# The last expert range: where the sparse-row sum, its addition to the residual and the final squares sit in the PE, DVE and ACT programs

A Trainium2 kernel in raw Bass, reviewed for correctness before it was run.

## The reference

~~~python
import math
import jax, jax.numpy as jnp
from jax import lax
import numpy as np
D_MODEL = 2048
BATCH = 1
SEQ = 256
DEPTH = 1
HEAD_DIM = 128
N_HEADS = D_MODEL // HEAD_DIM
N_HEADS_SB = N_HEADS // 2
N_HEADS_DIL = N_HEADS - N_HEADS_SB
D_SB = N_HEADS_SB * HEAD_DIM
D_DIL = N_HEADS_DIL * HEAD_DIM
QKV_WIDTH = 3 * (D_SB + D_DIL)
DILATED_BRANCHES = ((128, 1), (512, 4), (2048, 16))
QUERY_BLOCK = 128
D_FF = 5504
CONV_WIDTH = 3
ROPE_THETA = 10000.0
RMS_EPS = 1e-6
def rmsnorm(x, gain):
    xf = x.astype(jnp.float32)
    y = xf * lax.rsqrt(jnp.mean(xf * xf, axis=-1, keepdims=True) + RMS_EPS)
    return (y * gain.astype(jnp.float32)).astype(x.dtype)
def head_rmsnorm(o, gain):
    H, Dh = o.shape[1], o.shape[3]
    of = o.astype(jnp.float32)
    y = of * lax.rsqrt(jnp.mean(of * of, axis=-1, keepdims=True) + RMS_EPS)
    return (y * gain.astype(jnp.float32).reshape(1, H, 1, Dh)).astype(o.dtype)
def apply_rope(x):
    S, Dh = x.shape[2], x.shape[3]
    inv_freq = ROPE_THETA ** (-jnp.arange(0, Dh, 2, dtype=jnp.float32) / Dh)
    ang = jnp.arange(S, dtype=jnp.float32)[:, None] * inv_freq[None, :]
    cos, sin = jnp.cos(ang), jnp.sin(ang)
    x1, x2 = jnp.split(x.astype(jnp.float32), 2, axis=-1)
    out = jnp.concatenate([x1 * cos - x2 * sin, x2 * cos + x1 * sin], axis=-1)
    return out.astype(x.dtype)
def to_heads(t, n_heads):
    B, S, _ = t.shape
    return t.reshape(B, S, n_heads, HEAD_DIM).transpose(0, 2, 1, 3)
def stick_breaking_attention(q, k, v):
    S, Dh = q.shape[2], q.shape[3]
    scale = Dh ** -0.5
    outs = []
    for blk in range(S // QUERY_BLOCK):
        q0 = blk * QUERY_BLOCK
        n_keys = q0 + QUERY_BLOCK
        q_blk = q[:, :, q0:n_keys]
        k_pre, v_pre = k[:, :, :n_keys], v[:, :, :n_keys]
        z = jnp.einsum('bhqd,bhkd->bhqk', q_blk, k_pre).astype(jnp.float32) * scale
        q_pos = q0 + jnp.arange(QUERY_BLOCK)
        k_pos = jnp.arange(n_keys)
        causal = k_pos[None, :] < q_pos[:, None]
        log_beta = jax.nn.log_sigmoid(z)
        log_keep = jnp.where(causal, jax.nn.log_sigmoid(-z), 0.0)
        log_remain = lax.cumsum(log_keep, axis=3, reverse=True) - log_keep
        a = jnp.where(causal, jnp.exp(log_beta + log_remain), 0.0)
        outs.append(jnp.einsum('bhqk,bhkd->bhqd', a.astype(v.dtype), v_pre))
    return jnp.concatenate(outs, axis=2)
def dilated_branch(q, k, v, window, dilation):
    B, H, S, Dh = q.shape
    n_back = window // dilation
    QB = QUERY_BLOCK
    L = S // dilation
    n_blocks = -(-L // QB)
    Lp = n_blocks * QB
    scale = Dh ** -0.5
    def to_sub(t):
        return t.reshape(B, H, L, dilation, Dh).transpose(0, 1, 3, 2, 4)
    qs = jnp.pad(to_sub(q), ((0, 0), (0, 0), (0, 0), (0, Lp - L), (0, 0)))
    pad_kv = ((0, 0), (0, 0), (0, 0), (QB, Lp - L), (0, 0))
    ks = jnp.pad(to_sub(k), pad_kv)
    vs = jnp.pad(to_sub(v), pad_kv)
    qb = qs.reshape(B, H, dilation, n_blocks, QB, Dh)
    def band(t):
        prev = t[:, :, :, :Lp].reshape(B, H, dilation, n_blocks, QB, Dh)
        cur = t[:, :, :, QB:QB + Lp].reshape(B, H, dilation, n_blocks, QB, Dh)
        return jnp.concatenate([prev, cur], axis=4)
    kb, vb = band(ks), band(vs)
    s = jnp.einsum('bhrnqd,bhrnkd->bhrnqk', qb, kb).astype(jnp.float32) * scale
    q_idx = jnp.arange(n_blocks)[:, None] * QB + jnp.arange(QB)[None, :]
    k_idx = jnp.arange(n_blocks)[:, None] * QB - QB + jnp.arange(2 * QB)[None, :]
    dist = q_idx[:, :, None] - k_idx[:, None, :]
    valid = (dist >= 0) & (dist <= n_back) & (k_idx[:, None, :] >= 0)
    s = jnp.where(valid, s, -jnp.inf)
    m = jnp.max(s, axis=-1, keepdims=True)
    p = jnp.exp(s - m)
    den = jnp.sum(p, axis=-1, keepdims=True)
    out = jnp.einsum('bhrnqk,bhrnkd->bhrnqd', p.astype(v.dtype), vb).astype(jnp.float32) / den
    lse = (m + jnp.log(den))[..., 0]
    out = out.reshape(B, H, dilation, Lp, Dh)[:, :, :, :L]
    out = out.transpose(0, 1, 3, 2, 4).reshape(B, H, S, Dh)
    lse = lse.reshape(B, H, dilation, Lp)[:, :, :, :L].transpose(0, 1, 3, 2).reshape(B, H, S)
    return out, lse
def dilated_attention(q, k, v):
    outs, lses = [], []
    for window, dilation in DILATED_BRANCHES:
        o, l = dilated_branch(q, k, v, window, dilation)
        outs.append(o)
        lses.append(l)
    w = jax.nn.softmax(jnp.stack(lses, axis=0), axis=0)
    out = jnp.sum(w[..., None] * jnp.stack(outs, axis=0), axis=0)
    return out.astype(q.dtype)
def conv_geglu_ffn(h, w_up, conv_w, conv_b, w_down):
    S = h.shape[1]
    u = jnp.einsum('bsd,df->bsf', h, w_up)
    up = jnp.pad(u, ((0, 0), (CONV_WIDTH - 1, 0), (0, 0)))
    u = sum(up[:, j:j + S] * conv_w[j] for j in range(CONV_WIDTH)) + conv_b
    gate, val = jnp.split(u, 2, axis=-1)
    y = jax.nn.gelu(gate, approximate=True) * val
    return jnp.einsum('bsf,fd->bsd', y, w_down)
def first_inputs(seed: int = 0) -> dict:
    key = jax.random.key(seed)
    ks = jax.random.split(key, 16)
    f32 = jnp.float32
    def gain(k, n):
        return 1.0 + 0.05 * jax.random.normal(k, (DEPTH, n), f32)
    return {
        'x': jax.random.normal(ks[0], (BATCH, SEQ, D_MODEL), f32),
        'pre_mix_gain': gain(ks[1], D_MODEL),
        'post_mix_gain': gain(ks[2], D_MODEL),
        'pre_ffn_gain': gain(ks[3], D_MODEL),
        'post_ffn_gain': gain(ks[4], D_MODEL),
        'w_in': jax.random.normal(ks[5], (DEPTH, D_MODEL, QKV_WIDTH), f32) * D_MODEL ** -0.5,
        'sb_out_gain': gain(ks[6], D_SB),
        'dil_out_gain': gain(ks[7], D_DIL),
        'w_out': jax.random.normal(ks[8], (DEPTH, D_SB + D_DIL, D_MODEL), f32) * (D_SB + D_DIL) ** -0.5,
        'w_up': jax.random.normal(ks[9], (DEPTH, D_MODEL, 2 * D_FF), f32) * D_MODEL ** -0.5,
        'conv_w': jax.random.normal(ks[10], (DEPTH, CONV_WIDTH, 2 * D_FF), f32) * CONV_WIDTH ** -0.5,
        'conv_b': 0.02 * jax.random.normal(ks[11], (DEPTH, 2 * D_FF), f32),
        'w_down': jax.random.normal(ks[12], (DEPTH, D_FF, D_MODEL), f32) * D_FF ** -0.5,
    }
def first_block(x, pre_mix_gain, post_mix_gain, pre_ffn_gain, post_ffn_gain, w_in,
              sb_out_gain, dil_out_gain, w_out, w_up, conv_w, conv_b, w_down):
    splits = [D_SB, 2 * D_SB, 3 * D_SB, 3 * D_SB + D_DIL, 3 * D_SB + 2 * D_DIL]
    for layer in range(DEPTH):
        h = rmsnorm(x, pre_mix_gain[layer])
        proj = jnp.einsum('bsd,de->bse', h, w_in[layer])
        q_sb, k_sb, v_sb, q_dl, k_dl, v_dl = jnp.split(proj, splits, axis=-1)
        o_sb = stick_breaking_attention(to_heads(q_sb, N_HEADS_SB), to_heads(k_sb, N_HEADS_SB),
                                        to_heads(v_sb, N_HEADS_SB))
        o_dl = dilated_attention(apply_rope(to_heads(q_dl, N_HEADS_DIL)),
                                 apply_rope(to_heads(k_dl, N_HEADS_DIL)),
                                 to_heads(v_dl, N_HEADS_DIL))
        o_sb = head_rmsnorm(o_sb, sb_out_gain[layer])
        o_dl = head_rmsnorm(o_dl, dil_out_gain[layer])
        B, _, S, _ = o_sb.shape
        mixed = jnp.concatenate([o_sb.transpose(0, 2, 1, 3).reshape(B, S, D_SB),
                                 o_dl.transpose(0, 2, 1, 3).reshape(B, S, D_DIL)], axis=-1)
        mix_out = jnp.einsum('bse,ed->bsd', mixed, w_out[layer])
        x = x + rmsnorm(mix_out, post_mix_gain[layer])
        h = rmsnorm(x, pre_ffn_gain[layer])
        f = conv_geglu_ffn(h, w_up[layer], conv_w[layer], conv_b[layer], w_down[layer])
        x = x + rmsnorm(f, post_ffn_gain[layer])
    return x
MIX_WIDTH = D_MODEL
LRU_WIDTH = MIX_WIDTH // 2
GMLP_WIDTH = MIX_WIDTH - LRU_WIDTH
IN_WIDTH = 2 * LRU_WIDTH + 2 * GMLP_WIDTH
LRU_HEADS = 8
LRU_HEAD_DIM = LRU_WIDTH // LRU_HEADS
CONV_WIDTH_2 = 4
CONV_LEFT = 2
LRU_C = 8.0
GMLP_HEADS = 8
GMLP_HEAD_DIM = GMLP_WIDTH // GMLP_HEADS
CHUNK = 128
PEER_HEADS = 8
PEER_KEYS = 128
PEER_EXPERTS = PEER_KEYS * PEER_KEYS
PEER_TOPK = 16
PEER_QDIM = 256
PEER_HALF = PEER_QDIM // 2
PEER_BLOCK = 128
EPS = 1e-6
def rms_norm(x, g):
    xf = x.astype(jnp.float32)
    y = xf * lax.rsqrt(jnp.mean(xf * xf, axis=-1, keepdims=True) + EPS)
    return (y * g.astype(jnp.float32)).astype(x.dtype)
def layer_norm(x, g, b):
    xf = x.astype(jnp.float32)
    mu = jnp.mean(xf, axis=-1, keepdims=True)
    xc = xf - mu
    y = xc * lax.rsqrt(jnp.mean(xc * xc, axis=-1, keepdims=True) + EPS)
    return (y * g.astype(jnp.float32) + b.astype(jnp.float32)).astype(x.dtype)
def centred_depthwise_conv(x, w, b):
    S = x.shape[1]
    xp = jnp.pad(x, ((0, 0), (CONV_LEFT, CONV_WIDTH_2 - 1 - CONV_LEFT), (0, 0)))
    y = b + xp[:, 0:S] * w[0]
    for k in range(1, CONV_WIDTH_2):
        y = y + xp[:, k:k + S] * w[k]
    return y
def _recurrence_combine(left, right):
    a_l, b_l = left
    a_r, b_r = right
    return a_l * a_r, a_r * b_l + b_r
def rglru(x, w_a, b_a, w_x, b_x, lam, reverse):
    B, S, _ = x.shape
    xh = x.reshape(B, S, LRU_HEADS, LRU_HEAD_DIM)
    r = jax.nn.sigmoid(jnp.einsum('bshc,hce->bshe', xh, w_a.astype(jnp.float32)).reshape(B, S, LRU_WIDTH) + b_a.astype(jnp.float32))
    i = jax.nn.sigmoid(jnp.einsum('bshc,hce->bshe', xh, w_x.astype(jnp.float32)).reshape(B, S, LRU_WIDTH) + b_x.astype(jnp.float32))
    log_a = -LRU_C * jax.nn.softplus(-lam.astype(jnp.float32)) * r
    a = jnp.exp(log_a)
    u = jnp.sqrt(-jnp.expm1(2.0 * log_a)) * (i * x)
    _, h = lax.associative_scan(_recurrence_combine, (a, u), reverse=reverse, axis=1)
    return h
def recurrent_group(xr, gr, conv_w, conv_b, w_a, b_a, w_x, b_x, lam):
    xc = centred_depthwise_conv(xr, conv_w, conv_b).astype(jnp.float32)
    h = (rglru(xc, w_a[0], b_a[0], w_x[0], b_x[0], lam[0], reverse=False)
         + rglru(xc, w_a[1], b_a[1], w_x[1], b_x[1], lam[1], reverse=True))
    return (jax.nn.gelu(gr.astype(jnp.float32)) * h).astype(xr.dtype)
def spatial_gating_group(gu, gv, ln_g, ln_b, w_s, b_s):
    B, S, _ = gv.shape
    u = jax.nn.gelu(gu)
    v = layer_norm(jax.nn.gelu(gv), ln_g, ln_b)
    vc = v.reshape(B, S // CHUNK, CHUNK, GMLP_HEADS, GMLP_HEAD_DIM)
    mixed = jnp.einsum('hpq,bnqhc->bnphc', w_s, vc) + b_s.T[None, None, :, :, None]
    return u * mixed.reshape(B, S, GMLP_WIDTH)
def peer(x, w_q, sub_keys, expert_u, expert_v):
    B, S, D = x.shape
    q = (x @ w_q).reshape(B, S, PEER_HEADS, 2, PEER_HALF)
    s = jnp.einsum('bshpk,hpnk->bshpn', q, sub_keys).astype(jnp.float32)
    top_s, top_i = lax.top_k(s, PEER_TOPK)
    cand_s = (top_s[..., 0, :, None] + top_s[..., 1, None, :]).reshape(B, S, PEER_HEADS, PEER_TOPK * PEER_TOPK)
    cand_i = (top_i[..., 0, :, None] * PEER_KEYS + top_i[..., 1, None, :]).reshape(B, S, PEER_HEADS, PEER_TOPK * PEER_TOPK)
    best_s, pos = lax.top_k(cand_s, PEER_TOPK)
    ids = jnp.take_along_axis(cand_i, pos, axis=-1)
    g = jax.nn.softmax(best_s, axis=-1).astype(x.dtype)
    n_blk = (B * S) // PEER_BLOCK
    xb = x.reshape(n_blk, PEER_BLOCK, D)
    ib = ids.reshape(n_blk, PEER_BLOCK, PEER_HEADS * PEER_TOPK)
    gb = g.reshape(n_blk, PEER_BLOCK, PEER_HEADS * PEER_TOPK)
    def block(args):
        xt, it, gt = args
        u = jnp.take(expert_u, it, axis=0)
        act = jax.nn.gelu(jnp.einsum('td,tkd->tk', xt, u)) * gt
        v = jnp.take(expert_v, it, axis=0)
        return jnp.einsum('tk,tkd->td', act, v)
    out = lax.map(block, (xb, ib, gb))
    return out.reshape(B, S, D)
def second_inputs(seed: int = 0) -> dict:
    key = jax.random.key(seed)
    ks = jax.random.split(key, 24)
    f32 = jnp.float32
    nrm = lambda k, shape, scale: jax.random.normal(k, shape, f32) * scale
    lam_u = jax.random.uniform(ks[10], (DEPTH, 2, LRU_WIDTH), f32, minval=0.9, maxval=0.999)
    lam_base = lam_u ** (1.0 / LRU_C)
    return {
        "x": nrm(ks[0], (BATCH, SEQ, D_MODEL), 1.0),
        "mix_norm_g": 1.0 + nrm(ks[1], (DEPTH, D_MODEL), 0.02),
        "w_in": nrm(ks[2], (DEPTH, D_MODEL, IN_WIDTH), D_MODEL ** -0.5),
        "conv_w": nrm(ks[3], (DEPTH, CONV_WIDTH_2, LRU_WIDTH), CONV_WIDTH_2 ** -0.5),
        "conv_b": nrm(ks[4], (DEPTH, LRU_WIDTH), 0.02),
        "lru_w_a": nrm(ks[5], (DEPTH, 2, LRU_HEADS, LRU_HEAD_DIM, LRU_HEAD_DIM), LRU_HEAD_DIM ** -0.5),
        "lru_b_a": nrm(ks[6], (DEPTH, 2, LRU_WIDTH), 0.02),
        "lru_w_x": nrm(ks[7], (DEPTH, 2, LRU_HEADS, LRU_HEAD_DIM, LRU_HEAD_DIM), LRU_HEAD_DIM ** -0.5),
        "lru_b_x": nrm(ks[8], (DEPTH, 2, LRU_WIDTH), 0.02),
        "lru_lambda": jnp.log(lam_base) - jnp.log1p(-lam_base),
        "gmlp_ln_g": 1.0 + nrm(ks[11], (DEPTH, GMLP_WIDTH), 0.02),
        "gmlp_ln_b": nrm(ks[12], (DEPTH, GMLP_WIDTH), 0.02),
        "gmlp_w_s": nrm(ks[13], (DEPTH, GMLP_HEADS, CHUNK, CHUNK), 0.5 * CHUNK ** -0.5),
        "gmlp_b_s": 1.0 + nrm(ks[14], (DEPTH, GMLP_HEADS, CHUNK), 0.1),
        "w_out": nrm(ks[15], (DEPTH, MIX_WIDTH, D_MODEL), MIX_WIDTH ** -0.5),
        "ffn_norm_g": 1.0 + nrm(ks[16], (DEPTH, D_MODEL), 0.02),
        "peer_w_q": nrm(ks[17], (DEPTH, D_MODEL, PEER_HEADS * PEER_QDIM), D_MODEL ** -0.5),
        "peer_sub_keys": nrm(ks[18], (DEPTH, PEER_HEADS, 2, PEER_KEYS, PEER_HALF), PEER_HALF ** -0.5),
        "peer_u": nrm(ks[19], (DEPTH, PEER_EXPERTS, D_MODEL), D_MODEL ** -0.5),
        "peer_v": nrm(ks[20], (DEPTH, PEER_EXPERTS, D_MODEL), PEER_HEADS ** -0.5),
        "final_norm_g": 1.0 + nrm(ks[21], (D_MODEL,), 0.02),
    }
def second_block(x, mix_norm_g, w_in, conv_w, conv_b, lru_w_a, lru_b_a, lru_w_x, lru_b_x, lru_lambda,
              gmlp_ln_g, gmlp_ln_b, gmlp_w_s, gmlp_b_s, w_out, ffn_norm_g, peer_w_q, peer_sub_keys,
              peer_u, peer_v, final_norm_g):
    h = x
    for l in range(DEPTH):
        n = rms_norm(h, mix_norm_g[l])
        z = n @ w_in[l]
        xr = z[..., :LRU_WIDTH]
        gr = z[..., LRU_WIDTH:2 * LRU_WIDTH]
        gu = z[..., 2 * LRU_WIDTH:2 * LRU_WIDTH + GMLP_WIDTH]
        gv = z[..., 2 * LRU_WIDTH + GMLP_WIDTH:]
        a_out = recurrent_group(xr, gr, conv_w[l], conv_b[l], lru_w_a[l], lru_b_a[l],
                                lru_w_x[l], lru_b_x[l], lru_lambda[l])
        b_out = spatial_gating_group(gu, gv, gmlp_ln_g[l], gmlp_ln_b[l], gmlp_w_s[l], gmlp_b_s[l])
        h = h + jnp.concatenate([a_out, b_out], axis=-1) @ w_out[l]
        h = h + peer(rms_norm(h, ffn_norm_g[l]), peer_w_q[l], peer_sub_keys[l], peer_u[l], peer_v[l])
    return rms_norm(h, final_norm_g)
def setup_inputs(seed=0):
    out = dict(first_inputs(seed))
    for name, value in second_inputs(seed + 1).items():
        if name != "x":
            out[name + "_2"] = value
    return out
def reference(
    x, pre_mix_gain, post_mix_gain, pre_ffn_gain, post_ffn_gain, w_in, sb_out_gain,
    dil_out_gain, w_out, w_up, conv_w, conv_b, w_down, mix_norm_g_2, w_in_2, conv_w_2, conv_b_2,
    lru_w_a_2, lru_b_a_2, lru_w_x_2, lru_b_x_2, lru_lambda_2, gmlp_ln_g_2, gmlp_ln_b_2,
    gmlp_w_s_2, gmlp_b_s_2, w_out_2, ffn_norm_g_2, peer_w_q_2, peer_sub_keys_2, peer_u_2,
    peer_v_2, final_norm_g_2,
):
    x = first_block(
        x, pre_mix_gain, post_mix_gain, pre_ffn_gain, post_ffn_gain, w_in, sb_out_gain,
        dil_out_gain, w_out, w_up, conv_w, conv_b, w_down,
    )
    return second_block(
        x, mix_norm_g_2, w_in_2, conv_w_2, conv_b_2, lru_w_a_2, lru_b_a_2, lru_w_x_2, lru_b_x_2,
        lru_lambda_2, gmlp_ln_g_2, gmlp_ln_b_2, gmlp_w_s_2, gmlp_b_s_2, w_out_2, ffn_norm_g_2,
        peer_w_q_2, peer_sub_keys_2, peer_u_2, peer_v_2, final_norm_g_2,
    )
_drawn_inputs = setup_inputs
def setup_inputs(seed=0):
    import zlib
    import numpy as np
    out = dict(_drawn_inputs(seed))
    spreads = {}
    factors = {'mix_norm_g_2': 3.428,
     'lru_b_a_2': 32.302,
     'lru_b_x_2': 8.0,
     'gmlp_ln_g_2': 35.243,
     'gmlp_ln_b_2': 38.586,
     'ffn_norm_g_2': 30.168,
     'final_norm_g_2': 8.019,
     'conv_b_2': 2.908,
     'gmlp_b_s_2': 3.747}
    for name, (base, spread) in spreads.items():
        noise = np.random.default_rng([zlib.crc32(name.encode()), seed]).standard_normal(out[name].shape)
        drawn = base * np.exp(spread * noise) if base else spread * noise
        out[name] = __import__('jax').numpy.asarray(drawn.astype(out[name].dtype))
    for name, factor in factors.items():
        out[name] = (out[name] * factor).astype(out[name].dtype)
    return out
~~~

## The kernel before

This version deadlocked:

~~~text
DeadlockException: Deadlock detected!
simulate(): machine quiescent with 42 timeline(s) still parked — deadlock:
  core 0 I-1535: parked on SemWait { wait: SyncWait { sync_type: semaphore, id: 108, ant_name: Some("s_lo_dve"), wait_mode: sem_ge_imm, wait_value: Some(965), wait_reg: None }, receive_overhead_ns: 0 }
  core 0 I-23925: parked on DeviceAcquire { device: Engine { engine: PE, component: WAIT_STAGE }, role: OTHER, parts: DeviceParts { mask: 65535, mode: 0 } }
  core 0 I-23925: parked on SemWait { wait: SyncWait { sync_type: semaphore, id: 108, ant_name: Some("s_lo_dve"), wait_mode: sem_ge_imm, wait_value: Some(965), wait_reg: None }, receive_overhead_ns: 29 }
  core 0 I-23926: parked on DeviceAcquire { device: Engine { engine: PE, component: WAIT_STAGE }, role: OTHER, parts: DeviceParts { mask: 65535, mode: 0 } }
  core 0 I-23927: parked on DeviceAcquire { device: Engine { engine: PE, component: WAIT_STAGE }, role: OTHER, parts: DeviceParts { mask: 65535, mode: 0 } }
  core 0 I-23928: parked on DeviceAcquire { device: Engine { engine: PE, component: WAIT_STAGE }, role: OTHER, parts: DeviceParts { mask: 65535, mode: 0 } }
  core 0 I-23929: parked on DeviceAcquire { device: Engine { engine: PE, component: WAIT_STAGE }, role: OTHER, parts: DeviceParts { mask: 65535, mode: 0 } }
  core 0 I-23930: parked on DeviceAcquire { device: Engine { engine: PE, component: WAIT_STAGE }, role: OTHER, parts: DeviceParts { mask: 65535, mode: 0 } }
[cut]
~~~

Parts that the change does not touch are left out, as marked.

~~~python
import concourse.bass as bass
from concourse import mybir
import numpy as np
F32 = mybir.dt.float32
F32R = mybir.dt.float32r
U32 = mybir.dt.uint32
F16 = mybir.dt.float16
ALU = mybir.AluOpType
ACT = mybir.ActivationFunctionType
AX = mybir.AxisListType
D = 2048
T = 256
TS = 32
TD = T - TS
KC = D // 128
FF = 5504
NF = FF // 128
EPS = 1e-6
SCALE = 128 ** -0.5
NEG = -1e30
KB = 1024
BASE = 16512
NR, NQ, LA = 3, 8, 4
RANGES = [(0, 43), (43, 86), (86, 128)]
NI = 43
MIX = [c for h in range(8) for c in (h, 8 + h)]
WO_ORDER = ([(0, k) for k in MIX[:14] + [15]] + [(1, k) for k in MIX[:14] + [15]] + [(0, 7), (1, 7)] +
            [(2, k) for k in MIX] + [(3, k) for k in MIX])
WO2_ORDER = [0, 1, 2, 3, 4, 5, 8, 9, 10, 11, 12, 13, 14, 15, 6, 7]
P_V = 0
P_QK = P_V + 4 * 16
P_WO = P_QK + 4 * 32
P_UP = P_WO + 4 * 16
P_DN = P_UP + 4 * 86
P_GV = P_DN + 4 * 43
P_IN = P_GV + 4 * 8
P_WO2 = P_IN + 4 * 24
P_Q = P_WO2 + 4 * 16
P_U, P_VV = [], []
# ... lines 40 to 44 left out
NP = _p
NT = NP // 4
# ... lines 47 to 57 left out
ROWS = 128 * TS // 128
NROW = 2 * ROWS
PLACES = [P_U[r] + 4 + 10 * k for r in (1, 2) for k in range((16, 15)[r - 1])]
PLACES += [P_VV[r] + NI + 3 + int(3.5 * k) for r in range(3) for k in range((36, 36, 26)[r])]
SLOT = {p - P_U[0]: k for k, p in enumerate(sorted(PLACES))}
# ... lines 63 to 71 left out
def build(nc, A, out):
    sems = {}
    def S(name):
        if name not in sems:
            sems[name] = nc.alloc_semaphore("s_" + name)
# ... lines 77 to 79 left out
    RA, RB, RC = 78, 110, 142
# ... lines 81 to 92 left out
    XA, XB = Mat(at, "XA", RA), Mat(at, "XB", RB)
    ps = nc.alloc_psum_tensor("ps", [128, 8, 512], F32)
# ... lines 95 to 98 left out
    QK = at("QK", RC + 16, [128, 4, 2, T])
# ... lines 100 to 114 left out
    Y = Mat(at, "Y", RB, NF)
# ... lines 116 to 138 left out
    SG = NI * TD / 256
    S_, G_ = at("S_", RB, [128, NI, TD]), at("G_", RB + SG, [128, NI, TD])
# ... lines 141 to 144 left out
    OJ = [at(f"OJ{i}", o + i, [128, 4, 128], F16) for i in range(2)]
    OI = [at(f"OI{i}", o + 2 + 0.375 * i, [128, 4, NI], F16) for i in range(2)]
    OG = [at(f"OG{i}", o + 2.75 + 0.6875 * i, [128, 2, 4, NI], F16) for i in range(2)]
# ... lines 148 to 170 left out
    S_BUSY = int((SG - 16) * 256 / TD)
    xd = nc.dram_tensor("x_mid", [2, 128, D], F32)
# ... lines 173 to 571 left out
    ATT_END = 16 * 7 + 16 + 17
# ... lines 573 to 622 left out
    FFN_END = 8 * NF + 4
# ... lines 624 to 839 left out
    DECP = 18
# ... lines 841 to 997 left out
    GATE_STEP = [2.0, 2.8, 2.7]
    NG = TD // 4
# ... lines 1000 to 1046 left out
            e.wait_ge(S("hrep"), 16 * (128 // TS))
        elif r == 0 and i == S_BUSY:
            e.wait_ge(S("sel"), 2)
        e.copy(S_[:, i, :], bank[u_bank(r) + i % 2][:, TD:2 * TD]).then_inc(S("u_part"), 1)
    def dve_u_sum(e, r, s):
        i, left = divmod(s - 6, 4)
        i0, i1 = RANGES[r]
        if left or not 0 <= i < i1 - i0:
            return
        e.wait_ge(S("u_part"), i0 + i + 1)
        e.tensor_tensor(S_[:, i, :], S_[:, i, :], bank[u_bank(r) + i % 2][:, 0:TD], ALU.add).then_inc(S("u_sum"), 1)
    def act_gelu(e, r, s):
        i, left = divmod(s - 8, 4)
        i0, i1 = RANGES[r]
        if left or not 0 <= i < i1 - i0:
            return
        e.wait_ge(S("u_sum"), i0 + i + 1)
        e.activation(S_[:, i, :], S_[:, i, :], ACT.Gelu_apprx_tanh).then_inc(S("s_gelu"), 1)
    def dve_gated(e, r, p):
        i0, i1 = RANGES[r]
        i = p + 12
        if 0 <= i < i1 - i0 - 1:
            todo = [i]
        elif i == i1 - i0 + 1:
            todo = [i1 - i0 - 1]
        else:
            return
        for i in todo:
            e.wait_ge(S("s_gelu"), i0 + i + 1)
            if i == 0:
                e.wait_ge(S("g_ev"), NG * (r + 1))
            e.tensor_tensor(G_[:, i, :], S_[:, i, :], G_[:, i, :], ALU.mult).then_inc(S("gated_s"), 1)
    def act_act(e, r, p):
        i = p + 9
        i0, i1 = RANGES[r]
        if not 0 <= i < i1 - i0:
            return
        e.wait_ge(S("gated_s"), i0 + i + 1)
        e.copy(ah[:, i, :], G_[:, i, :]).then_inc(S("a_hi"), 1)
    def dve_act(e, r, p):
        i = p + 7
        i0, i1 = RANGES[r]
        if not 0 <= i < i1 - i0:
            return
        e.wait_ge(S("a_hi"), i0 + i + 1)
        e.tensor_tensor(al[:, i, :], G_[:, i, :], ah[:, i, :].bitcast(F32), ALU.subtract).then_inc(S("a_lo"), 1)
    def u_bank(r):
        return 4 * (r % 2)
    def v_bank(r, f):
        return (u_bank(r) + 4 * (1 - f % 2)) % 8
    def experts_out(e, r, f, i):
        i0, i1 = RANGES[r]
        g = P_VV[r] + (i1 - i0) * f + i
        wait_piece(e, g)
        hi, lo = hiR[:, g % NQ, :], loR[:, g % NQ, :]
        for j in range(4):
            wh, wl = hi[:, j * 128:(j + 1) * 128], lo[:, j * 128:(j + 1) * 128]
            b = bank[v_bank(r, f) + j]
            e.matmul(b[:, 0:2 * TD].rearrange("p (a t) -> p a t", a=2), wh, hl[:, :, i, :], start=(i == 0), stop=False,
                     skip_group_check=True)
            m = e.matmul(b[:, 0:TD], wl, hl[:, 0, i, :], start=False, stop=(i == i1 - i0 - 1), skip_group_check=True)
        m.then_inc(S("piece"), 1)
    def dve_v_sum(e, r, s):
        f, d = divmod(s, RANGES[r][1] - RANGES[r][0])
        if d != 1 or not 1 <= f <= 4:
            return
        f -= 1
        e.wait_ge(S("piece"), P_VV[r] + (RANGES[r][1] - RANGES[r][0]) * (f + 1))
        to = yT[f // 2][:, 4 * (f % 2):4 * (f % 2) + 4, :]
        b = v_bank(r, f)
        if r:
            e.wait_ge(S("v_sum"), 8 * (r - 1) + 2 * f + 2)
            e.tensor_tensor(to, to, ps[:, b:b + 4, 0:TD], ALU.add).then_inc(S("v_sum"), 1)
        else:
            e.tensor_copy(to, ps[:, b:b + 4, 0:TD]).then_inc(S("v_sum"), 1)
        e.wait_ge(S("v_sum"), 8 * r + 2 * f + 1)
        e.tensor_tensor(to, to, ps[:, b:b + 4, TD:2 * TD], ALU.add).then_inc(S("v_sum"), 1)
    def row_of(s):
        k = SLOT.get(s, NROW)
        return None if k == NROW else k - (k > NROW)
    def pool_rows(e, s):
        m = row_of(s - 1)
        todo = []
        if s == min(SLOT) - 14:
            e.wait_ge(S("sp_ix"), 2 + 3 * (128 // TS))
            e.wait_ge(S("x_out"), 16)
            todo = [0, 1]
        elif m is not None and m + 2 < 2 * NROW:
            e.wait_ge(S("sp_use"), m + 1)
            todo = [m + 2]
        for m in todo:
            e.indirect_dma_start(ring[m % 2][:, :], None, A["u_rows" if m < NROW else "v_rows"],
                                 bass.IndirectOffsetOnAxis(ap=idx[:, m % NROW // 2, m % 2:m % 2 + 1], axis=0)).then_inc(
                S(f"row{m % 2}"), 16)
    def act_rows(e, s):
        if SLOT.get(s - 1) == NROW:
            e.wait_ge(S("sp_dot"), 1)
            e.activation(gated[:, :], gated[:, :], ACT.Gelu_apprx_tanh).then_inc(S("sp_gelu"), 1)
    def dve_rows(e, s):
        if SLOT.get(s - 2) == NROW:
            e.wait_ge(S("sp_gelu"), 1)
            e.wait_ge(S("sp_ix"), 2 + 3 * (128 // TS))
            e.tensor_tensor(gated[:, :], gated[:, :], gs[:, :], ALU.mult).then_inc(S("sp_a"), 1)
        m = row_of(s)
        if m is not None:
            e.wait_ge(S(f"row{m % 2}"), 16 * (m // 2 + 1))
            rg, cs = ring[m % 2][:, :], slice(1024 * (m % 2), 1024 * (m % 2) + 1024)
            j = m % NROW // 2
            if m < NROW:
                if m == 0:
                    e.wait_ge(S("hrep"), 16 * (128 // TS))
                e.scalar_tensor_tensor(rg, rg, 1.0, hrep[:, cs], ALU.mult, ALU.mult,
                                       accum_out=dots[:, j, m % 2:m % 2 + 1]).then_inc(S("sp_use"), 1)
            elif j == 0:
                e.wait_ge(S("sp_a"), 1)
                e.tensor_scalar(vsum[:, cs], rg, gated[:, 0:1], None, ALU.mult).then_inc(S("sp_use"), 1)
            else:
                e.wait_ge(S("sp_use"), m - 1)
                e.scalar_tensor_tensor(vsum[:, cs], rg, gated[:, j:j + 1], vsum[:, cs], ALU.mult, ALU.add).then_inc(
                    S("sp_use"), 1)
        if SLOT.get(s) == NROW:
            e.wait_ge(S("sp_use"), NROW)
            e.tensor_tensor(gated[:, :], dots[:, :, 0], dots[:, :, 1], ALU.add).then_inc(S("sp_dot"), 1)
    Y_AT = [NI - 1 + 26 + (NI - 1) * f for f in range(3)]
    def y_bank(f, tb):
        return v_bank(2, f) + tb
    def pe_y_turn(e, f):
        e.wait_ge(S("v_sum"), 16 + 2 * f + 2)
        for tb, n in ((0, 128), (1, TD - 128)):
            for j in range(4):
                m = e.transpose(bank[y_bank(f, tb)][0:n, j * 128:(j + 1) * 128],
                                yT[f // 2][:, 4 * (f % 2) + j, 128 * tb:128 * tb + n], ident[:, :])
            m.then_inc(S("y_tr"), 1)
    def pe_rows_sum(e):
        e.wait_ge(S("sp_use"), 2 * NROW)
        e.wait_ge(S("end_const"), 48)
        for f in range(4):
            m = e.matmul(bank[v_bank(2, 2) + f][:, :], sel4[:, :], vsum[:, quarter(f)], start=True, stop=True)
        m.then_inc(S("sp_sum"), 1)
    def dve_rows_sum(e):
        e.wait_ge(S("sp_sum"), 1)
        own = slice(TD - 128, 128)
        e.wait_ge(S("end_const"), 48)
        for f in range(4):
            e.tensor_tensor(xr[own, 1, quarter(f)], xr[own, 1, quarter(f)], bank[v_bank(2, 2) + f][own, :],
                            ALU.add).then_inc(S("sp_x"), 1)
    def dve_y_sum(e, f):
        cs = quarter(f)
        for tb, n in ((0, 128), (1, TD - 128)):
            e.wait_ge(S("y_tr"), 2 * f + tb + 1)
            if f == 0:
                e.wait_ge(S("end_const"), 48)
            e.tensor_tensor(xr[0:n, tb, cs], xr[0:n, tb, cs], bank[y_bank(f, tb)][0:n, :], ALU.add).then_inc(
                S("xacc"), 1)
    def act_x_square(e, f):
        for tb in range(2):
            e.wait_ge(S("xacc"), 2 * f + tb + 1)
            if tb:
                e.wait_ge(S("sp_x"), 4)
            e.activation(junk4[:, tb, :], xr[:, tb, quarter(f)], ACT.Square,
                         accum_out=st[:, 120 + 4 * tb + f:121 + 4 * tb + f]).then_inc(S("xfsq"), 1)
    def pe_program(e):
        e.wait_ge(S("ident"), 16)
        for q in range(4):
            pe_norm_turn(e, 0, q)
        for fb in range(4):
            pair = (2 * (fb % 2), 2 * (fb % 2) + 1)
            if fb >= 2:
                e.wait_ge(S("vt"), 2 * (fb - 1))
            for k in range(KC):
                if fb == 0 and k % 4 == 0:
                    e.wait_ge(S("nlo"), 2 * (k // 4) + 2)
                moving(e, P_V + 16 * fb + k, XA.h[:, k, :], XA.l[:, k, :], [bank[b][:, :] for b in pair], k == 0,
                       k == KC - 1)
        for j in range(32):
            e.wait_ge(S("vt"), 6)
            if j >= 2:
                e.wait_ge(S("qk"), j - 1)
            for q in range(4):
                stationary(e, P_QK + 4 * j + q, q, XA, bank[j % 2][:, 0:T])
                pe_attention(e, 4 * j + q)
        for n, (fb, k) in enumerate(WO_ORDER):
            pair = out_banks[0][fb]
            if n == 0:
                e.wait_ge(S("qk"), 32)
            if (fb, k) == (1, 0):
                e.wait_ge(S("dl_pt"), 8)
                e.wait_ge(S("dl_ln"), 16)
            if fb >= 2 and k == 0:
                e.wait_ge(S("fo"), 2 * (fb - 1))
                e.wait_ge(S("fsq"), 2 * (fb - 1))
            e.wait_ge(S("dl_lo" if k >= 8 else "sb_lo"), k % 8 + 1)
            moving(e, P_WO + n, XB.h[:, k, :], XB.l[:, k, :], [bank[b][:, :] for b in pair], k == 0,
                   k == (7 if fb < 2 else 15))
            pe_attention(e, 128 + n)
        for q in range(4):
            pe_norm_turn(e, 1, q)
        for j in range(2 * NF):
            if j < 4:
                e.wait_ge(S("fo"), 8)
                e.wait_ge(S("fsq"), 8)
            elif j >= 8:
                e.wait_ge(S("conv"), 2 * (j - 7))
            for q in range(4):
                if j < 2:
                    e.wait_ge(S("nlo"), 8 + 2 * q + 2)
                stationary(e, P_UP + 4 * j + q, q, XA, bank[j % 8][:, 0:T])
        for fb in range(4):
            pair = out_banks[1][fb]
            e.wait_ge(S("conv"), (160, 164, 168, 172)[fb])
            for k in range(NF):
                if fb == 0:
                    e.wait_ge(S("y_lo"), k + 1)
                moving(e, P_DN + NF * fb + k, Y.h[:, k, :], Y.l[:, k, :], [bank[b][:, :] for b in pair], k == 0,
                       k == NF - 1)
        for q in range(4):
            pe_norm_turn(e, 2, q)
        for fb in range(2):
            if fb == 0:
                e.wait_ge(S("fo"), 16)
                e.wait_ge(S("fsq"), 16)
            for k in range(KC):
                if fb == 0 and k % 4 == 0:
                    e.wait_ge(S("nlo"), 16 + 2 * (k // 4) + 2)
                moving(e, P_GV + 16 * fb + k, XB.h[:, k, :], XB.l[:, k, :],
                       [bank[2 * fb][:, :], bank[2 * fb + 1][:, :]], k == 0, k == KC - 1)
        for j in range(24):
            if j < 3:
                e.wait_ge(S("gv"), 2 if j < 2 else 4)
            else:
                e.wait_ge(S("inev"), j - 2)
            for q in range(4):
                stationary(e, P_IN + 4 * j + q, q, XB, bank[j % 3][:, 0:T])
                pe_mixer(e, 4 * j + q)
        for fb in range(4):
            pair = (2 * (fb % 2), 2 * (fb % 2) + 1)
            if fb == 0:
                e.wait_ge(S("inev"), 24)
            elif fb >= 2:
                e.wait_ge(S("x2"), 2 * (fb - 1))
            for n, k in enumerate(WO2_ORDER):
                if fb == 0:
                    e.wait_ge(S("l_lo" if k < 8 else "gm_lo"), k % 8 + 1)
                elif fb == 1 and n == 0:
                    e.wait_ge(S("gm_add"), 8)
                moving(e, P_WO2 + 16 * fb + n, XA.h[:, k, :], XA.l[:, k, :], [bank[b][:, :] for b in pair], n == 0,
                       n == KC - 1)
                pe_mixer(e, 96 + 16 * fb + n)
        for q in range(4):
            pe_norm_turn(e, 3, q)
        for c in range(16):
            if c == 0:
                e.wait_ge(S("x2"), 8)
            elif c >= 4:
                e.wait_ge(S("qT"), c - 3)
            for q in range(4):
                if c == 0:
                    e.wait_ge(S("nlo"), 24 + 2 * q + 2)
                stationary(e, P_Q + 4 * c + q, q, XA, bank[c % 4][:, 0:T])
                pe_choice(e, 4 * c + q)
        for r, (i0, i1) in enumerate(RANGES):
            n = i1 - i0
            for i in range(n):
                if r and i == 0:
                    e.wait_ge(S("v_sum"), 8 * r - 2)
                if r == 0 and i == 0:
                    e.wait_ge(S("qT"), 16)
                if i >= 2:
                    e.wait_ge(S("u_sum"), i0 + i - 1)
                for q in range(4):
                    experts_in(e, P_U[r] + 4 * i + q, q, bank[u_bank(r) + i % 2])
                    if r == 0:
                        pe_choice(e, 64 + 4 * i + q)
                    pe_gates(e, r, 4 * i + q)
            for f in range(4):
                if f == 0:
                    e.wait_ge(S("v_sum"), 8 * r)
                elif f == 1:
                    e.wait_ge(S("u_sum"), i1)
                    e.wait_ge(S("g_ev"), NG * (r + 1))
                else:
                    e.wait_ge(S("v_sum"), 8 * r + 2 * f - 2)
                    if r == 2:
                        e.wait_ge(S("xacc"), 2 * f - 2)
                for i in range(n):
                    if f == 0:
                        e.wait_ge(S("a_lo"), i0 + i + 1)
                    experts_out(e, r, f, i)
                    for y in range(3):
                        if r == 2 and n * f + i == Y_AT[y]:
                            pe_y_turn(e, y)
        pe_rows_sum(e)
        pe_y_turn(e, 3)
    def act_program(e):
        ss = st[:, 0:6]
        e.wait_ge(S("x0"), 16)
        e.activation(tmp0[:, 0, :], x[:, 0, :], ACT.Square, accum_out=ss[:, 0:1]).then_inc(S("x0sq"), 1)
        split_hi(e, 0)
        e.wait_ge(S("x0sq"), 1)
        e.wait_ge(S("x1sq"), 1)
        e.wait_ge(S("cst"), 2)
        act_root(e, 0, ss)
        split_hi(e, 2)
        for q in range(4):
            act_norm_hi(e, 0, q)
        e.wait_ge(S("start_const"), 48)
        e.activation(lz[:, 16:32], lv[:, 72:88], ACT.Abs).then_inc(S("lam_a"), 1)
        e.wait_ge(S("lam_a"), 1)
        e.activation(lz[:, 0:16], lz[:, 16:32], ACT.Exp, scale=-1.0).then_inc(S("lam_a"), 1)
        for i in range(64):
            split_hi(e, P_V + i + LA)
            if i % 16 == 0 and i:
                act_values(e, i // 16 - 1)
        for s in range(128):
            split_hi(e, P_QK + s + LA)
            if s == 0:
                act_values(e, 3)
            act_attention(e, s)
        for n in range(64):
            split_hi(e, P_WO + n + LA)
            act_attention(e, 128 + n)
            for fb, end in ((0, 30), (1, 31), (2, 47)):
                if n == end + 1:
                    if fb == 0:
                        e.wait_ge(S("sb_lo"), 8)
                        e.wait_ge(S("dl_lo"), 8)
                    e.wait_ge(S("piece"), P_WO + end + 1)
                    act_out_square(e, 0, fb, P_WO + end + 1)
        e.wait_ge(S("piece"), P_UP)
        act_out_square(e, 0, 3, P_UP)
        act_branch(e, 0)
        for q in range(4):
            act_norm_hi(e, 1, q)
        e.wait_ge(S("start_const"), 48)
        for s in range(8 * NF):
            split_hi(e, P_UP + s + LA)
            act_ffn(e, s)
        for n in range(4 * NF):
            split_hi(e, P_DN + n + LA)
            act_ffn(e, 8 * NF + n)
            if n % NF == 0 and n:
                e.wait_ge(S("piece"), P_DN + n)
                act_out_square(e, 1, n // NF - 1, P_DN + n)
        e.wait_ge(S("piece"), P_GV)
        act_out_square(e, 1, 3, P_GV)
        act_branch(e, 1)
        for q in range(4):
            act_norm_hi(e, 2, q)
        for n in range(32):
            split_hi(e, P_GV + n + LA)
            if n == 16:
                act_gv(e, 0)
        for s in range(96):
            split_hi(e, P_IN + s + LA)
            if s == 0:
                act_gv(e, 1)
            act_layer_norm(e, s)
            act_mixer(e, s)
        for n in range(64):
            split_hi(e, P_WO2 + n + LA)
            act_mixer(e, 96 + n)
            if n % 16 == 1 and n > 16:
                act_x2_square(e, n // 16 - 1)
        act_x2_square(e, 3)
        e.wait_ge(S("part"), 5)
        act_root(e, 5, st[:, 96:102])
        for q in range(4):
            act_norm_hi(e, 3, q)
        for s in range(64):
            split_hi(e, P_Q + s + LA)
            act_choice(e, s)
        for r, (i0, i1) in enumerate(RANGES):
            n = 4 * (i1 - i0)
            for s in range(n):
                split_hi(e, P_U[r] + s + LA)
                if r == 0:
                    act_choice(e, 64 + s)
                act_u_part(e, r, s)
                act_gelu(e, r, s)
                act_gates(e, r, s)
                act_act(e, r, s - n)
                act_rows(e, P_U[r] - P_U[0] + s)
            for s in range(n):
                split_hi(e, P_VV[r] + s + LA)
                if s < 5:
                    act_u_part(e, r, n + s)
                    act_gelu(e, r, n + s)
                act_act(e, r, s)
                act_rows(e, P_VV[r] - P_U[0] + s)
                for f in range(3):
                    if r == 2 and s == Y_AT[f] + 8:
                        act_x_square(e, f)
        act_x_square(e, 3)
        e.wait_ge(S("part"), 6)
        act_root(e, 6, st[:, 128:134])
    def act_values(e, fb):
        pair = (2 * (fb % 2), 2 * (fb % 2) + 1)
        e.wait_ge(S("piece"), P_V + 16 * fb + 16)
        for tb in range(2):
            e.copy(vt[:, tb, quarter(fb)], bank[pair[tb]][:, :]).then_inc(S("vt"), 1)
    def act_gv(e, fb):
        e.wait_ge(S("piece"), P_GV + 16 * fb + 16)
        for tb in range(2):
            e.activation(gv[:, tb, quarter(fb)], bank[2 * fb + tb][:, :], ACT.Gelu_apprx_tanh).then_inc(S("gv"), 1)
    def act_x2_square(e, fb):
        for tb in range(2):
            e.wait_ge(S("x2"), 2 * fb + tb + 1)
            if fb:
                e.wait_ge(S("x2sq"), 2 * fb + tb - 1)
            e.activation(junk3[:, tb, :], x[:, tb, quarter(fb)], ACT.Square,
                         accum_out=st[:, 88 + 4 * tb + fb:89 + 4 * tb + fb]).then_inc(S("x2sq"), 1)
    def dve_program(e):
        ss = st[:, 0:6]
        e.memset(cst[:, 0:1], EPS).then_inc(S("cst"), 1)
        e.memset(cst[:, 1:2], 1.0).then_inc(S("cst"), 1)
        e.wait_ge(S("x1"), 16)
        e.scalar_tensor_tensor(tmp0[:, 1, :], x[:, 1, :], 1.0, x[:, 1, :], ALU.mult, ALU.mult,
                               accum_out=ss[:, 1:2]).then_inc(S("x1sq"), 1)
        split_lo(e, 0)
        dve_root(e, 0, ss)
        dve_norm_scale(e, 0, 0)
        for q in range(4):
            if q < 3:
                dve_norm_scale(e, 0, q + 1)
            dve_norm_lo(e, 0, q)
            if q == 1:
                split_lo(e, 2)
        for i in range(64):
            split_lo(e, P_V + i + LA)
            dve_lambda(e, i)
        for s in range(128):
            split_lo(e, P_QK + s + LA)
            dve_attention(e, s)
        for n in range(64):
            split_lo(e, P_WO + n + LA)
            dve_attention(e, 128 + n)
            for fb, end in ((0, 30), (1, 31), (2, 47)):
                if n == end + 1:
                    if fb == 0:
                        e.wait_ge(S("sb_val"), 8)
                        e.wait_ge(S("dl_val"), 8)
                    dve_out_evac(e, 0, fb, P_WO + end + 1)
        dve_out_evac(e, 0, 3, P_UP)
        dve_branch(e, 0)
        dve_norm(e, 1)
        e.wait_ge(S("start_const"), 48)
        for s in range(8 * NF):
            split_lo(e, P_UP + s + LA)
            dve_ffn(e, s)
        for n in range(4 * NF):
            split_lo(e, P_DN + n + LA)
            dve_ffn(e, 8 * NF + n)
            if n % NF == 0 and n:
                dve_out_evac(e, 1, n // NF - 1, P_DN + n)
        dve_out_evac(e, 1, 3, P_GV)
        dve_branch(e, 1)
        dve_norm(e, 2)
        for i in range(8):
            e.memset(xp[i][:, 0:2], 0.0).then_inc(S("xpz"), 1)
            e.memset(xp[i][:, 258:260], 0.0).then_inc(S("xpz"), 1)
        for n in range(32):
            split_lo(e, P_GV + n + LA)
        for s in range(96):
            split_lo(e, P_IN + s + LA)
            dve_layer_norm(e, s - 1)
            dve_mixer(e, s)
        for n in range(64):
            split_lo(e, P_WO2 + n + LA)
            dve_mixer(e, 96 + n)
            if n % 16 == 0 and n:
                dve_x2(e, n // 16 - 1)
        dve_x2(e, 3)
        e.wait_ge(S("x2sq"), 8)
        dve_sum_parts(e, 5, 88)
        dve_root(e, 5, st[:, 96:102])
        dve_norm(e, 3)
        for s in range(64):
            split_lo(e, P_Q + s + LA)
            dve_choice(e, s)
        for r, (i0, i1) in enumerate(RANGES):
            n = 4 * (i1 - i0)
            for s in range(n):
                split_lo(e, P_U[r] + s + LA)
                if r == 0:
                    dve_choice(e, 64 + s)
                else:
                    dve_v_sum(e, r - 1, P_U[r] - P_VV[r - 1] + s)
                dve_u_sum(e, r, s)
                dve_gates(e, r, s)
                dve_gated(e, r, s - n)
                dve_act(e, r, s - n)
                dve_rows(e, P_U[r] - P_U[0] + s)
            for s in range(n):
                split_lo(e, P_VV[r] + s + LA)
                if s < 4:
                    dve_u_sum(e, r, n + s)
                dve_gated(e, r, s)
                dve_act(e, r, s)
                if s < n:
                    dve_v_sum(e, r, s)
                dve_rows(e, P_VV[r] - P_U[0] + s)
                for f in range(3):
                    if r == 2 and s == Y_AT[f] + 4:
                        dve_y_sum(e, f)
        dve_v_sum(e, 2, 4 * (RANGES[2][1] - RANGES[2][0]) + 1)
        dve_rows_sum(e)
        dve_y_sum(e, 3)
        e.wait_ge(S("xfsq"), 8)
        dve_sum_parts(e, 6, 120)
        dve_root(e, 6, st[:, 128:134])
        e.wait_ge(S("end_const"), 48)
        for tb in range(2):
            for fb in range(4):
                e.scalar_tensor_tensor(xr[:, tb, quarter(fb)], xr[:, tb, quarter(fb)], st[:, 132 + tb:133 + tb],
                                       gf[:, quarter(fb)], ALU.mult, ALU.mult).then_inc(S("y_out"), 1)
    def dve_x2(e, fb):
        e.wait_ge(S("piece"), P_WO2 + 16 * fb + 16)
        for tb in range(2):
            e.tensor_tensor(x[:, tb, quarter(fb)], x[:, tb, quarter(fb)], bank[2 * (fb % 2) + tb][:, :],
                            ALU.add).then_inc(S("x2"), 1)
    def dve_lambda(e, i):
        e_, z_, z2, pl, sp_ = (lz[:, 16 * j:16 * j + 16] for j in range(5))
        lam, c2, c4 = lv[:, 72:88], lz[:, 80:96], st[:, 200:216]
        n = i - 8
        if n == 0:
            e.wait_ge(S("lam_a"), 2)
        if 1 <= n <= 24:
            e.wait_ge(S("lam"), n)
        if n == 0:
            e.tensor_scalar(z2, e_, 2.0, None, ALU.add).then_inc(S("lam"), 1)
        elif n == 1:
            e.reciprocal(z2, z2).then_inc(S("lam"), 1)
        elif n == 2:
            e.tensor_tensor(z_, e_, z2, ALU.mult).then_inc(S("lam"), 1)
        elif n == 3:
            e.tensor_tensor(z2, z_, z_, ALU.mult).then_inc(S("lam"), 1)
        elif n == 4:
            e.tensor_scalar(pl, z2, 1.0 / 17, 1.0 / 15, ALU.mult, ALU.add).then_inc(S("lam"), 1)
        elif 5 <= n < 19:
            if n % 2:
                e.tensor_tensor(pl, pl, z2, ALU.mult).then_inc(S("lam"), 1)
            else:
                e.tensor_scalar(pl, pl, 1.0 / (13 - (n - 6)), None, ALU.add).then_inc(S("lam"), 1)
        elif n == 19:
            e.tensor_tensor(pl, pl, z_, ALU.mult).then_inc(S("lam"), 1)
        elif n == 20:
            e.tensor_scalar(sp_, lam, -1.0, 0.0, ALU.mult, ALU.max).then_inc(S("lam"), 1)
        elif n == 21:
            e.scalar_tensor_tensor(sp_, pl, 2.0, sp_, ALU.mult, ALU.add).then_inc(S("lam"), 1)
        elif n == 22:
            e.tensor_scalar(c2, sp_, -4.0, None, ALU.mult).then_inc(S("lam"), 1)
        elif n == 23:
            e.tensor_scalar(c4, sp_, -8.0, None, ALU.mult).then_inc(S("lam"), 1)
    def pool_program(e):
        for s in range(128):
            pool_attention(e, s)
        for n in range(64):
            pool_attention(e, 128 + n)
        for s in range(FFN_END):
            pool_ffn(e, s)
        for s in range(-LA, 96):
            split_lo(e, P_IN + s + LA, True)
            if s >= 0:
                pool_layer_norm(e, s - 1)
                pool_mixer(e, s)
        for n in range(64):
            split_lo(e, P_WO2 + n + LA, True)
            pool_mixer(e, 96 + n)
        for s in range(64):
            split_lo(e, P_Q + s + LA, True)
        for s in range(P_VV[2] + 4 * (RANGES[2][1] - RANGES[2][0]) - P_U[0]):
            pool_rows(e, s)
    def load(e, name, dst, src):
        e.dma_start(dst, src).then_inc(S(name), 16)
    def sp_program(e):
        load(e, "x0", x[:, 0, :], A["x"][0])
        load(e, "x1", x[:, 1, :], A["x"][1])
        load(e, "gp", gp[:, :], A["g_pre_mix"].partition_broadcast(128))
        load(e, "ident", ident[:, :], A["ident"])
        for n in range(NR):
            fetch(e, n)
        load(e, "start_const", lv[:, :], A["lv"])
        load(e, "start_const", hg[:, :], A["head_gain"])
        load(e, "start_const", cw[:, :, :], A["convw"])
        for n in range(NR, NT):
            fetch(e, n)
            if n == NR:
                for dst, name in ((cosT, "cosT"), (sinT, "sinT"), (perm, "perm"), (am_dl, "am_dl"),
                                  (mul_dl, "mul_dl"), (am_sb, "am_sb"), (tri, "tri"), (ones, "ones")):
                    load(e, "att_const", dst[:, :], A[name])
                load(e, "att_const", g1[:, :], A["g_post_mix"].partition_broadcast(128))
            elif n == P_WO // 4 + 7:
                e.wait_ge(S("sb_lo"), 8)
                e.wait_ge(S("dl_lo"), 8)
                load(e, "g2", g2[:, :], A["g_pre_ffn"].partition_broadcast(128))
            elif n == P_DN // 4 + 4:
                e.wait_ge(S("piece"), P_DN)
                load(e, "ffn_const", g3[:, :], A["g_post_ffn"].partition_broadcast(128))
                load(e, "ffn_const", g4[:, :], A["g_mix2"].partition_broadcast(128))
            elif n == P_GV // 4 + 4:
                e.wait_ge(S("piece"), P_GV)
                e.wait_ge(S("ntr"), 24)
                load(e, "mix_const", lng[:, :], A["ln_g"].partition_broadcast(128))
                load(e, "mix_const", lnb[:, :], A["ln_b"].partition_broadcast(128))
                for i in range(2):
                    load(e, f"lw{i}", lw[i][:, :, :], A["lw"][i])
                load(e, "mix_const", wsT[:, :, :], A["wsT"])
                load(e, "mix_const", bsb[:, :, :].rearrange("p a b -> p (a b)"), A["bs"].partition_broadcast(128))
            elif n == P_WO2 // 4 + 7:
                e.wait_ge(S("gm_lo"), 8)
                load(e, "peer_const", g5[:, :], A["g_ffn2"].partition_broadcast(128))
                load(e, "peer_const", skT[:, :, :], A["skT"])
                load(e, "peer_const", io16[:, :], A["iota"][0:16].partition_broadcast(128))
                load(e, "peer_const", ioh[:, :], A["iota_h"].partition_broadcast(128))
            elif n == P_Q // 4 + 4:
                e.wait_ge(S("ntmp"), 32)
                load(e, "x_out", xd.ap().rearrange("t p d -> p t d"), x[:, :, :])
                for j in range(128 // TS):
                    load(e, "hrep", hrep[TS * j:TS * j + TS, :], tmp3[TD - 128:128, 1, :])
            elif n == P_VV[2] // 4 + 4:
                e.wait_ge(S("piece"), P_VV[2])
                load(e, "end_const", gf[:, :], A["g_final"].partition_broadcast(128))
                load(e, "end_const", sel4[:, :], A["sel4"])
                load(e, "end_const", xr[:, :, :], xd.ap().rearrange("t p d -> p t d"))
            for p in range(3):
                if n == P_IN // 4 + 6 * p + 10:
                    for i in range(2):
                        e.wait_ge(S("gates"), 2 * p + i + 1)
                        load(e, f"lw{i}", lw[i][:, :, :], A["lw"][2 * p + 2 + i])
        for n in range(4):
# ... lines 1677 to 1711 left out
def _stat(W):
    K, F = W.shape
    return np.ascontiguousarray(W.reshape(K // 128, 128, F // 128, 128).transpose(2, 1, 0, 3)).reshape(
        F // 128, 128, -1)
def _mov(W, pieces=None):
    K, F = W.shape
# ... lines 1718 to 1722 left out
def kernel(**inputs):
    import concourse.bacc as _bacc
    from concourse.bass_utils import run_bass_kernel_spmd as _run
    I = {n: np.asarray(a) for n, a in inputs.items()}
# ... lines 1727 to 1774 left out
    for n, v in a.items():
        v = np.ascontiguousarray(v)
        arrays[f"in_{n}_dram"] = v
        aps[n] = nc.dram_tensor(f"in_{n}_dram", v.shape, mybir.dt.from_np(v.dtype), kind="ExternalInput").ap()
    o = nc.dram_tensor("out_0_dram", (2, 128, D), F32, kind="ExternalOutput").ap()
# ... lines 1780 to 1783 left out
~~~

## The change

The row sum for the last 32 tokens used to run after the whole expert loop, while ACT's first final square already needed its result in the middle of that loop. The change issues `pe_rows_sum` after piece 144 of the last output range, puts `dve_rows_sum` at DVE step 147, and moves the squares to steps 150, 153 and 161. Banks 4 to 7 are lent to the row sum between the evacuation of the third output quarter and its transposes. New waits on `v_sum` and `sp_x` guard that loan.

~~~diff
--- before.py
+++ after.py
@@ -1167,20 +1167,25 @@
         if SLOT.get(s) == NROW:
             e.wait_ge(S("sp_use"), NROW)
             e.tensor_tensor(gated[:, :], dots[:, :, 0], dots[:, :, 1], ALU.add).then_inc(S("sp_dot"), 1)
     Y_AT = [NI - 1 + 26 + (NI - 1) * f for f in range(3)]
+    ROWS_AT = Y_AT[2] - 8
+    SQUARE_AT = [ROWS_AT + 6, ROWS_AT + 9, ROWS_AT + 17]
     def y_bank(f, tb):
         return v_bank(2, f) + tb
     def pe_y_turn(e, f):
         e.wait_ge(S("v_sum"), 16 + 2 * f + 2)
+        if f >= 2:
+            e.wait_ge(S("sp_x"), 4)
         for tb, n in ((0, 128), (1, TD - 128)):
             for j in range(4):
                 m = e.transpose(bank[y_bank(f, tb)][0:n, j * 128:(j + 1) * 128],
                                 yT[f // 2][:, 4 * (f % 2) + j, 128 * tb:128 * tb + n], ident[:, :])
             m.then_inc(S("y_tr"), 1)
     def pe_rows_sum(e):
         e.wait_ge(S("sp_use"), 2 * NROW)
         e.wait_ge(S("end_const"), 48)
+        e.wait_ge(S("v_sum"), 16 + 6)
         for f in range(4):
             m = e.matmul(bank[v_bank(2, 2) + f][:, :], sel4[:, :], vsum[:, quarter(f)], start=True, stop=True)
         m.then_inc(S("sp_sum"), 1)
     def dve_rows_sum(e):
@@ -1334,9 +1339,10 @@
                     experts_out(e, r, f, i)
                     for y in range(3):
                         if r == 2 and n * f + i == Y_AT[y]:
                             pe_y_turn(e, y)
-        pe_rows_sum(e)
+                    if r == 2 and n * f + i == ROWS_AT:
+                        pe_rows_sum(e)
         pe_y_turn(e, 3)
     def act_program(e):
         ss = st[:, 0:6]
         e.wait_ge(S("x0"), 16)
@@ -1433,9 +1439,9 @@
                     act_gelu(e, r, n + s)
                 act_act(e, r, s)
                 act_rows(e, P_VV[r] - P_U[0] + s)
                 for f in range(3):
-                    if r == 2 and s == Y_AT[f] + 8:
+                    if r == 2 and s == SQUARE_AT[f]:
                         act_x_square(e, f)
         act_x_square(e, 3)
         e.wait_ge(S("part"), 6)
         act_root(e, 6, st[:, 128:134])
@@ -1544,13 +1550,14 @@
                 dve_act(e, r, s)
                 if s < n:
                     dve_v_sum(e, r, s)
                 dve_rows(e, P_VV[r] - P_U[0] + s)
+                if r == 2 and s == ROWS_AT + 3:
+                    dve_rows_sum(e)
                 for f in range(3):
                     if r == 2 and s == Y_AT[f] + 4:
                         dve_y_sum(e, f)
         dve_v_sum(e, 2, 4 * (RANGES[2][1] - RANGES[2][0]) + 1)
-        dve_rows_sum(e)
         dve_y_sum(e, 3)
         e.wait_ge(S("xfsq"), 8)
         dve_sum_parts(e, 6, 120)
         dve_root(e, 6, st[:, 128:134])
~~~

## The check

The check is the build for the chip, then a run in the instruction-level simulator with its race detector on. The run must end, and the outputs must be finite and agree with the reference within bounds. The ways it can end:

A. it passes
B. a data race: two accesses to the same memory (SBUF, PSUM or DRAM) that nothing orders, a PSUM bank conflict among them
C. a semaphore race: a wait that different increments can meet, or an increment or clear that is not ordered with a wait and can change what the wait sees
D. deadlock or hang: instructions wait on each other for ever, whether the build finds the cycle, the simulator stops, or the run times out
E. NaN or inf turns up in an output or on the way
F. wrong values: finite, but they differ from the reference by more than the check allows
G. a read of memory that was never written or still holds another tile's data, or an access out of bounds
H. the build refuses the kernel: no space, an operand or instruction that the hardware rules do not allow, or a check of the builder such as low-precision accumulation
I. the chip stops the program with an error

## The review, before the run

**The old cycle.** `act_x_square(0)` stood at ACT step 76 and waited for `sp_x` 4. Only `dve_rows_sum`, after the whole loop, produced that. ACT stopped splitting, DVE's low parts stopped, and PE parked on `s_lo_dve`.

**New order in numbers (r = 2, n = 42).** `Y_AT` is [68, 110, 152], `ROWS_AT` is 144 and `SQUARE_AT` is [150, 153, 161].
- The last row place is 46 + int(3.5·25) = 133. There are 31 + 98 = 129 places: 128 rows and one dot-sum place. `sp_use` therefore reaches 128 at DVE step 133.
- `v_sum` 22 comes at DVE step 127.
- PE finishes piece 144 once DVE has done step 140, so the waits for `sp_use` and `v_sum` in `pe_rows_sum` can be met.
- DVE step 147 needs `sp_sum` from PE after piece 144. ACT step 150 needs `sp_x` 4 from DVE step 147. PE after piece 152 needs the same.
- DVE step 156 needs `y_tr` 5 and 6 from PE after 152. ACT step 161 needs `xacc` 6 from DVE step 156.
- Every edge points backwards, so no cycle remains.

**PSUM.** `v_bank(2, 2)` is 4 and `v_bank(2, 3)` is 0.
- The row sum fills banks 4–7 while the f = 3 group is open in banks 0–3. Its `start=True` cannot clear those bits, because clearing covers only the written bank (Trainium skill, "PSUM — Partial Sum Buffer").
- The f = 2 results have left banks 4–7 by `e.wait_ge(S("v_sum"), 16 + 6)`. The f = 0 transposes were consumed before f = 2 began, by the `xacc` wait.
- `pe_y_turn(2)` reuses banks 4 and 5 after `e.wait_ge(S("sp_x"), 4)`. `pe_y_turn(3)` uses banks 0 and 1 after `v_sum` 24. Safe.

**xr.** `dve_rows_sum` writes rows 96–127 of block 1 and `dve_y_sum` writes rows 0–95 there. They are disjoint, and ACT waits for both through `xacc` and `sp_x`. Safe.

**Rows.** Each ring half has its own semaphore. The refill waits for `sp_use` m + 1, and `vsum` is accumulated after `sp_use` m − 1. PE reads it after all 128. Safe.

**Counts.** `sp_sum` 1, `sp_x` 4, `y_tr` 8, `xacc` 8, `xfsq` 8 and `end_const` 48 all match their waits.

**Least trusted: `junk4` in `act_x_square`.** Each call writes `junk4[:, tb, :]`, the same two slices for every f.
- The sister function `act_x2_square` guards this reuse with `e.wait_ge(S("x2sq"), 2 * fb + tb - 1)`. No visible data flow but the rewrite of `junk3` calls for that wait. `act_x_square` has no such wait.
- With the old spacing of 42 steps an order came indirectly. A later `split_hi` fed PE, and PE's `piece` count came back to ACT before the next square.
- The first two squares are now three steps apart. A piece split after the square at 150 is at least 155, and with eight slots ACT waits for that piece only around step 159. The square at 153 follows waits on pieces up to about 149, on `xacc` 3 and 4 (DVE step 114), and on the `sp_x` already met. None of these depends on the square at 150 having finished.
- Only ACT's program order separates the two writes. The kernel elsewhere treats program order as insufficient for dependent accesses, and the Trainium skill ("VectorE: DVE Perf Modes") reports stale same-engine reads without a semaphore.
- The pair 153 to 161 is linked through `split_hi` 160, DVE step 156 and `xacc` 5, provided ACT retires in order.
- The junk values are never used, so results would not suffer. The question is whether the detector exempts two in-order writes of one engine.

**Values.** The layout of `sel4` and the sparse indices are hidden, and the final row addition was never reached before. Some risk remains there. No new shapes, dtypes or unwritten reads appear.

Chances: A 0.38, B 0.43, C 0.02, D 0.04, E 0.01, F 0.08, G 0.02, H 0.01, I 0.01.

Forecast: B

## The result

The version failed with a data race.

~~~text
RaceCondition: Single-core race (core 0)
WRITE(junk4_200) without proper synchronization with prior op WRITE(junk4_200) which is Activation instruction #2181, but this WRITE is only synchronized with Activation instructions through #2178.
Prior Instruction I-29702 : ACT Activation wait:S[s_xacc]>=1 out=[dt.float32@junk4_200_set:[[1536, 128], [1, 512]], dt.float32@st_61_set+120:[[256, 128], [1, 1]]] in=[dt.float32@xr_198_set:[[4096, 128], [1, 512]], 0, 1, 0] func=ActivationFunctionType.Square  update:S[s_xfsq]++1
Current Instruction I-29710 : ACT Activation wait:S[s_xacc]>=3 out=[dt.float32@junk4_200_set:[[1536, 128], [1, 512]], dt.float32@st_61_set+121:[[256, 128], [1, 1]]] in=[dt.float32@xr_198_set+512:[[4096, 128], [1, 512]], 0, 1, 0] func=ActivationFunctionType.Square  update:S[s_xfsq]++1
~~~

## The repair

A later version passed the same check. Against the failing version:

~~~diff
--- before.py
+++ after.py
@@ -1202,18 +1202,20 @@
             if f == 0:
                 e.wait_ge(S("end_const"), 48)
             e.tensor_tensor(xr[0:n, tb, cs], xr[0:n, tb, cs], bank[y_bank(f, tb)][0:n, :], ALU.add).then_inc(
                 S("xacc"), 1)
     def act_x_square(e, f):
         for tb in range(2):
             e.wait_ge(S("xacc"), 2 * f + tb + 1)
             if tb:
                 e.wait_ge(S("sp_x"), 4)
+            if f:
+                e.wait_ge(S("xfsq"), 2 * f + tb - 1)
             e.activation(junk4[:, tb, :], xr[:, tb, quarter(f)], ACT.Square,
                          accum_out=st[:, 120 + 4 * tb + f:121 + 4 * tb + f]).then_inc(S("xfsq"), 1)
     def pe_program(e):
         e.wait_ge(S("ident"), 16)
         for q in range(4):
             pe_norm_turn(e, 0, q)
         for fb in range(4):
             pair = (2 * (fb % 2), 2 * (fb % 2) + 1)
             if fb >= 2:
~~~

## Why

**The fault.** `act_x_square` sends its unused full-width result to a scratch buffer: `e.activation(junk4[:, tb, :], xr[:, tb, quarter(f)], ACT.Square,`. The index holds `tb` but not `f`. Every call therefore rewrites the same two slices, and no wait in the function refers to the previous square.

The change put the squares for f = 0, 1 and 2 at `SQUARE_AT = [ROWS_AT + 6, ROWS_AT + 9, ROWS_AT + 17]`. `Y_AT` is [68, 110, 152] and `ROWS_AT` is 144, so they run at ACT steps 150, 153 and 161. The deadlocking version had them at `Y_AT[f] + 8`, which is 76, 118 and 160.

**How the message arises.** I-29702 waits for `s_xacc` 1 and accumulates into column 120 of `st`, so it is f = 0, tb = 0. I-29710 waits for `s_xacc` 3 and accumulates into column 121, so it is f = 1, tb = 0. Both write the tb = 0 slice of `junk4`.

The wait for `xacc` 3 is met by `dve_y_sum(1)` at DVE step 114. That is long before ACT step 150, so it says nothing about I-29702.

In the code shown, any other order has to come round through other engines, for example: ACT splits a piece, DVE makes its low part, PE uses it, and a later ACT wait sees the PE count. Here three steps are too few for such a loop. The tool gives the gap: the prior write is Activation instruction #2181, and the new one is "only synchronized with Activation instructions through #2178". Program order on ACT does not satisfy the detector.

The tb = 1 squares of f = 0 and f = 1 have the same shape, but the message names only the first pair.

**The repair.** It adds `if f:` and `e.wait_ge(S("xfsq"), 2 * f + tb - 1)`. In the lines shown, `xfsq` rises only at these squares, in the order (0,0), (0,1), (1,0) and so on. Square (f, tb) is number 2f + tb + 1, and the previous writer of its slice is number 2f + tb − 1. For (1, 0) the wait is 1, which is exactly I-29702. For (1, 1) it is 2, and for (3, 1) it is 6.

Each wait points to an earlier ACT instruction, so no cycle can form, and the final wait for `xfsq` 8 is unchanged. `act_x2_square` already guards `junk3` with the same formula on `x2sq`. The repair is a real completion order on the shared slice, so it cures the fault and does not merely silence the check.

**What is not to blame.** The repair leaves the moved `pe_rows_sum` and `dve_rows_sum`, the wait for `v_sum` 22, the waits for `sp_x` 4 and the loan of banks 4 to 7 as they were, and that version passed. For this race they matter only in that the row sum's new place pushed the first two squares together.

**Not settled.** Whether the old 42-step spacing would have met the detector is not run, because that version deadlocked. Whether the pair 153 to 161 needs the new wait is also not run, since the repair guards all later squares at once. Which instruction #2178 is cannot be told, because `split_hi` is left out.

## On a chip

Probably only the checker objects: both writes come from ACT, whose queue the skill pages call strict FIFO, the printed code never reads `junk4`, and the accumulated sums go to different columns of `st`. The skill pages measure stale same-engine reads without a semaphore, but nothing shown measures two unordered writes by ScalarE, and no chip run is shown.

## The review in hindsight

The review named the buffer, the pair of squares and the letter. The deciding step was to compare two sister functions: `act_x2_square` waits on `x2sq` before it rewrites `junk3`, and `act_x_square` has no such wait for `junk4`. It then computed the new distance, steps 150 and 153, and asked whether any wait between them depended on the first square having finished.

The review left open "whether the detector exempts two in-order writes of one engine" and kept A at 0.38. The review had already noted that no visible data flow but the rewrite of `junk3` explains the `x2sq` wait. That was evidence that same-engine rewrites need a semaphore here, and it could have carried more weight.

Two of its remarks remain unproven: that the old spacing was ordered indirectly, and that the pair 153 to 161 is linked. No run above tests either one.

## What to carry to other kernels

When work is moved closer together in a hand-synchronised kernel, list every scratch buffer that successive calls rewrite, including outputs nobody reads. For each, name the semaphore that shows the previous write has finished; program order on one engine did not satisfy the race detector here. Where a sister function waits before the same kind of reuse, treat the missing wait as a fault until another line supplies the order.
